# A change to a kernel

A Trainium2 kernel in raw Bass. Each change is traced through the code before it is run; then its result is given, and at the end why.

## The inputs

From the reference program:

~~~python
D_MODEL = 1024
BATCH = 1
SEQ = 512
DEPTH = 1
DEC_BATCH = 8
DEC_SEQ = 1
PAST_LEN = 4096
PAGE_SIZE = 128
CHUNK = 128
A_HEADS = 8
A_HEAD_DIM = D_MODEL // A_HEADS
A_WIDTH = A_HEADS * A_HEAD_DIM
B_HEAD_DIM = 64
B_HEADS = D_MODEL // B_HEAD_DIM
B_WIDTH = B_HEADS * B_HEAD_DIM
W_LORA = 64
A_LORA = 64
G_LORA = 128
SHIFT_WIDTH = 3 * B_WIDTH + W_LORA + A_LORA + G_LORA
OFF_U = 0
OFF_V = A_WIDTH
OFF_SHIFT = 2 * A_WIDTH
OFF_GATE_A = OFF_SHIFT + SHIFT_WIDTH
OFF_GATE_B = OFF_GATE_A + D_MODEL
IN_COLS = OFF_GATE_B + D_MODEL
N_GROUPS = 4
EXPERTS_PER_GROUP = 8
N_EXPERTS = N_GROUPS * EXPERTS_PER_GROUP
TOP_K = 2
D_EXPERT = 256
RMS_EPS = 1e-6
LN_EPS = 1e-5
GN_EPS = 64e-5
kernel_name = 'hybrid_sgu_rwkv7_hmoe_step'
~~~

The reference program's inputs, by name, type and shape:

~~~text
x_prompt: float32 [1, 512, 1024]
x_sample: float32 [8, 1, 1024]
state_wkv: float32 [1, 8, 16, 64, 64]
state_shift: float32 [1, 8, 3328]
norm_mix_w: float32 [1, 1024]
w_in: float32 [1, 1024, 7424]
sgu_ln_w: float32 [1, 8, 128]
sgu_ln_b: float32 [1, 8, 128]
sgu_w_s: float32 [1, 8, 128, 128]
sgu_b: float32 [1, 8, 128]
rwkv_mu: float32 [1, 3328]
w_lora_up: float32 [1, 64, 1024]
w_bias: float32 [1, 1024]
a_lora_up: float32 [1, 64, 1024]
a_bias: float32 [1, 1024]
g_lora_up: float32 [1, 128, 1024]
k_k: float32 [1, 1024]
k_a: float32 [1, 1024]
r_k: float32 [1, 16, 64]
lnx_w: float32 [1, 16, 64]
lnx_b: float32 [1, 16, 64]
proj_a: float32 [1, 1024, 1024]
proj_b: float32 [1, 1024, 1024]
w_out: float32 [1, 1024, 1024]
norm_ffn_w: float32 [1, 1024]
router_group: float32 [1, 1024, 4]
router_group_bias: float32 [1, 4]
router_expert: float32 [1, 1024, 32]
router_expert_bias: float32 [1, 32]
moe_w_gate: float32 [1, 32, 1024, 256]
moe_w_up: float32 [1, 32, 1024, 256]
moe_w_down: float32 [1, 32, 256, 1024]
norm_final_w: float32 [1024]
~~~

## The kernel

This version passes the check below. Parts that the changes do not touch are left out, as marked.

~~~python
import math
from collections import namedtuple
from contextlib import ExitStack
import concourse.bass as bass
from concourse import mybir
F32 = mybir.dt.float32
I32 = mybir.dt.int32
ALU = mybir.AluOpType
ACT = mybir.ActivationFunctionType
AX = mybir.AxisListType
P = 128
D = 1024
NK = D // P
# ... lines 14 to 17 left out
NT = TP // P
HD = 64
# ... lines 20 to 35 left out
CAP = P // 2
# ... lines 37 to 54 left out
    def __init__(self, eng, sem, base=0):
        self.eng, self.sem, self.n, self.base = eng, sem, 0, base
# ... lines 57 to 70 left out
        step.did(eng.scalar_tensor_tensor(out=t, in0=t, scalar=-0.5, in1=x, op0=ALU.mult, op1=ALU.mult))
        step.wait()
        step.did(eng.scalar_tensor_tensor(out=y, in0=t, scalar=1.5, in1=y, op0=ALU.add, op1=ALU.mult))
# ... lines 74 to 79 left out
    start, rows = VEC[name]
# ... lines 81 to 83 left out
    def sem(name):
        sems.append(nc.alloc_semaphore(name))
        return sems[-1]
# ... lines 87 to 95 left out
        step.did(eng.affine_select(out=view, in_=view, compare_op=op, fill=fill, base=base,
                                   pattern=pattern, channel_multiplier=cm))
# ... lines 98 to 111 left out
        rows = m.causal[HD * half:HD * (half + 1), :]
# ... lines 113 to 132 left out
    step.did(eng.scalar_tensor_tensor(out=out, in0=diff[:, :], scalar=mu, in1=cols[:, 1:T + 1],
                                      op0=ALU.mult, op1=ALU.add))
    step.wait()
def first_rows(eng, m, pair, own, sem):
    other = slice(HD, P) if own.start == 0 else slice(0, HD)
    which = own.start // HD
# ... lines 139 to 142 left out
    eng.tensor_tensor(m.L[own, pair, which, 0:CH], m.kk[own, pair, 0:CH], first, ALU.mult).then_inc(sem, 1)
# ... lines 144 to 187 left out
def product(eng, bank, w, x, first=True, last=True):
    for k in range(NK // 2):
        ins = eng.matmul(bank[:, 0:TH], w[:, k, :], x[:, k, :], start=(first and k == 0), stop=(last and k == NK // 2 - 1),
                         skip_group_check=True)
# ... lines 192 to 208 left out
def phase_inputs(nc, m, a):
    ctx, sb, ps, sem = open_phase(nc)
    with ctx:
# ... lines 212 to 214 left out
        before = [sb(f"rk_before{e}", [P, T]) for e in range(2)]
# ... lines 216 to 227 left out
        rows = m.k_flat[:, 0:P]
# ... lines 229 to 256 left out
        s_pi, s_ex, s_norm_used, s_first = (sem("f_" + n) for n in ("pi", "ex", "norm_used", "first"))
# ... lines 258 to 270 left out
        def _(eng):
# ... lines 272 to 295 left out
            for s in range(1, RKV_SETS):
# ... lines 297 to 300 left out
                if s >= 4 and s % 3 == 1:
# ... lines 302 to 304 left out
                    eng.wait_ge(s_first, 8 * 2 * (s // 3))
# ... lines 306 to 340 left out
        def _(eng):
            def turn_x(at, j):
# ... lines 343 to 347 left out
                for h in range(2):
                    if at >= 2:
                        eng.wait_ge(s_xe, 2 * (at - 2) + h + 1)
                    for k in range(4):
                        kk = 4 * h + k
# ... lines 353 to 357 left out
            eng.transpose(psv[:, 0:NVEC], rows[0:NVEC, :], m.ident[0:NVEC, 0:NVEC]).then_inc(s_vt, 1)
# ... lines 359 to 447 left out
        def _(eng):
# ... lines 449 to 463 left out
            for j in range(2, NT):
                eng.activation(x_tile[j], x_tile[j], ACT.Copy, scale=rstd[:, j:j + 1]).then_inc(s_scaled_late, 1)
            def turned(s):
                eng.wait_ge(s_prod, 7 * s + 1)
                if s >= 2:
                    eng.wait_ge(s_mixed, 2 * (s - 2) + 2)
                eng.activation(cols[s % 2][0][:, late], bank_x[:, 0:TH], ACT.Copy).then_inc(s_t1, 1)
            for n in range(2):
                eng.wait_ge(s_lp, n + 1)
                eng.activation(split(xcols[:, n, 1:T + 1]), halves(psl[n]), ACT.Copy).then_inc(s_le, 1)
# ... lines 474 to 476 left out
                if n == 0:
                    eng.activation(m.lora_in[0:HD, :], xs[0:HD, 0, :], ACT.Tanh).then_inc(s_lora, 1)
                    eng.activation(m.lora_in[HD:P, :], xs[HD:P, 0, :], ACT.Copy).then_inc(s_lora, 1)
# ... lines 480 to 492 left out
            def kept_sums(p):
                eng.wait_ge(s_bo, p + 1)
                eng.activation(split(ta[p % 2][:, :]), halves(psz), ACT.Copy).then_inc(s_bo_read, 1)
# ... lines 496 to 513 left out
            def roots(p):
                eng.wait_ge(s_ln, p + 1)
                eng.activation(at_pair(m.bonus, p), at_pair(m.bonus, p), ACT.Exp, scale=-0.5).then_inc(s_rn, 1)
            def exponentials(p):
                eng.wait_ge(s_scan, p + 1)
                eng.activation(m.pi[:, p, :], m.cum[:, p, 1:CH + 1], ACT.Exp, scale=-1.0).then_inc(s_pi, 1)
                eng.wait_ge(s_pi, p + 1)
                eng.activation(m.cum[:, p, 0:CH + 1], m.cum[:, p, 0:CH + 1], ACT.Exp).then_inc(s_ex, 1)
            def shifted(s, e):
                c = at_row(s % 3, s // 3 * 2 + e)
                mu, src = vec(m, "rwkv_mu")[:, c:c + 1], cols[s % 2][e]
# ... lines 525 to 531 left out
                eng.activation(before[e][:, 1:TP], src[:, 1:TP], ACT.Copy, scale=mu).then_inc(s_before, 1)
            def first_block(s):
                eng.wait_ge(s_prod, 7 * s + 3)
                eng.activation(cols[s % 2][0][:, early], bank_x[:, 0:TH], ACT.Copy).then_inc(s_xf, 1)
# ... lines 536 to 571 left out
        def _(eng):
# ... lines 573 to 578 left out
            def columns(at, j):
                n = P if j < NT else TS
                for h in range(2):
                    eng.wait_ge(s_xt, 2 * at + h + 1)
                    w = vec(m, "norm_mix_w")[:, 4 * h:4 * h + 4].unsqueeze(2).to_broadcast([P, 4, n])
                    src = psx[2 * (at % 2) + h][:, 0:4 * n].rearrange("p (k t) -> p k t", t=n)
                    eng.tensor_tensor(m.xT[:, 4 * h:4 * h + 4, j * P:j * P + n], src, w, ALU.mult).then_inc(s_xe, 1)
# ... lines 586 to 767 left out
def phase_chunks(nc, m, a):
    ctx, sb, ps, sem = open_phase(nc)
    with ctx:
# ... lines 771 to 801 left out
        def b64(ap, at=0):
# ... lines 803 to 972 left out
        def _(eng):
            def exponentials(c):
                if c > 1:
                    eng.wait_ge(s_bk, c * 4 - 4)
                eng.activation(pi[:, :, :], running(c, 1, CH + 1), ACT.Exp, scale=-1.0).then_inc(s_pi, 1)
                eng.wait_ge(s_pi, c)
                eng.activation(running(c, 0, CH + 1), running(c, 0, CH + 1), ACT.Exp).then_inc(s_px, 1)
            eng.activation(V[:, 1, :].rearrange("p (b n) -> p b n", b=TS), m.lw_sample[:, :, :].rearrange("p n b -> p b n"),
                           ACT.Exp).then_inc(s_lw, 1)
            for n, t in ((0, m.r), (2, m.k), (3, m.v), (4, m.kk), (5, m.br)):
                eng.activation(V[:, n, :].rearrange("p (b n) -> p b n", b=TS), t[:, :, TP:T].rearrange("p n b -> p b n"),
                               ACT.Copy).then_inc(s_lw, 1)
            eng.wait_ge(s_sh, 1)
            eng.activation(sh[:, :, :], bank[1][2][0:3 * NSH, 0:3 * P].rearrange("r (n c) -> r n c", n=3), ACT.Copy)\
               .then_inc(s_sh_e, 1)
            eng.wait_ge(s_sv, 1)
            eng.activation(m.sv[:, :, :], bank[1][3][:, 0:6 * HD].rearrange("p (n j) -> p n j", n=6), ACT.Copy)\
               .then_inc(s_sv_e, 1)
            for c in range(NC):
                for g in range(G):
                    eng.wait_ge(s_zt[g], c + 1)
                    eng.activation(Z[:, grp(g), :], b64(bank[g][0]), ACT.Copy).then_inc(s_z1[g], 1)
                for g in range(G):
                    if c:
                        eng.wait_ge(s_st[g], c)
                        eng.wait_ge(s_y[g], c)
                        eng.activation(wv[lo, grp(g), 0, :], st[lo, grp(g), :], ACT.Copy).then_inc(s_s0[g], 1)
                for g in range(G):
                    eng.wait_ge(s_tk[g], c + 1)
                    eng.activation(bkt[:, grp(g), :], b4(bank[g][2]), ACT.Copy).then_inc(s_bkt[g], 1)
                eng.wait_ge(s_tb[1], c + 1)
                eng.activation(wv[hi, grp(1), 0, :], b64(bank[1][3])[hi], ACT.Copy).then_inc(s_v_e[1], 1)
                eng.activation(wv[lo, grp(1), 1, :], b64(bank[1][3])[lo], ACT.Copy).then_inc(s_v_e[1], 1)
                for lv in range(NL):
                    if lv < NL - 1:
                        for g in range(G):
                            eng.wait_ge(s_z[g], c * (NL - 1) + lv + 1)
                            eng.activation(Z[:, grp(g), :], b64(bank[g][2]), ACT.Copy).then_inc(s_z_e[g], 1)
                    if lv == 2:
                        for g in range(G):
                            eng.wait_ge(s_rhs[g], c + 1)
                            eng.activation(rh[:, grp(g), :], b64(bank[g][0]), ACT.Copy).then_inc(s_rh_e[g], 1)
                    for g in range(G):
                        eng.wait_ge(s_x[g], c * NL + lv + 1)
                        eng.activation(X[:, grp(g), :], b64(bank[g][3]), ACT.Copy).then_inc(s_x_e[g], 1)
                    if lv == 0 and c + 1 < NC:
                        exponentials(c + 1)
                    if lv == 3:
                        for g in range(G):
                            eng.wait_ge(s_ry[g], c + 1)
                            eng.activation(m.r[:, grp(g), tokens(c)], b64(bank[g][0], GP * HD), ACT.Copy).then_inc(s_rh_e[g], 1)
                for g in range(G):
                    eng.wait_ge(s_u[g], c + 1)
                    eng.activation(wv[lo, grp(g), 0, :], b64(bank[g][2])[lo], ACT.Copy).then_inc(s_u_e[g], 1)
            for g in range(G):
                eng.wait_ge(s_fin, g + 1)
                eng.activation(sto[:, grp(g), :], b4(bank[g][2])[0:HD], ACT.Copy).then_inc(s_sto, 1)
# ... lines 1030 to 1155 left out
def phase_gating(nc, m, a):
    ctx, sb, ps, sem = open_phase(nc)
    with ctx:
# ... lines 1159 to 1197 left out
        def _(eng):
            for t, src in ((lnw, a["sgu_ln_w"]), (lnb, a["sgu_ln_b"])):
                eng.dma_start(t[:, :], row(src)).then_inc(s_row, 16)
# ... lines 1201 to 1219 left out
        def _(eng):
            def turn_v(h):
# ... lines 1222 to 1225 left out
                for c in range(NT):
                    eng.transpose(pst[:, c * P:(c + 1) * P], gv[:, h % 2, c * P:(c + 1) * P], m.ident[:, :])
                eng.transpose(psx[0:TS, 0:P], gv[:, h % 2, TP:T], m.ident[:, :]).then_inc(s_t, 1)
            def spatial(h):
# ... lines 1230 to 1234 left out
                eng.transpose(psw[:, 0:TS], vns[0:TS, h * P:(h + 1) * P], m.ident[0:TS, 0:TS]).then_inc(s_sp, 1)
# ... lines 1236 to 1290 left out
        def _(eng):
            def root(h):
# ... lines 1293 to 1296 left out
                eng.activation(rstd[:, :], lnv[:, :], ACT.Exp, scale=-0.5).then_inc(s_rs, 1)
            for h in range(NP + 1):
# ... lines 1299 to 1302 left out
                eng.activation(tile_a(h)[:, late], bank_x[:, 0:TH], ACT.Copy).then_inc(s_t1, 1)
# ... lines 1304 to 1312 left out
        def _(eng):
# ... lines 1314 to 1337 left out
            def turned(c):
                return pst[:, c * P:(c + 1) * P] if c < NT else psx[0:TS, 0:P]
            def rows(c):
                return P if c < NT else TS
            def moments(h):
                eng.wait_ge(s_t, h + 1)
                for c in range(NT + 1):
                    step.did(eng.bn_stats(st[0:rows(c), c, :], turned(c)))
# ... lines 1346 to 1351 left out
            def centred(h):
                if h == 0:
                    eng.wait_ge(s_row, 32)
                for c in range(NT + 1):
                    step.did(eng.scalar_tensor_tensor(out=turned(c), in0=turned(c), scalar=mv[0:rows(c), c, 0:1],
                                                      in1=lnw[0:rows(c), h * P:(h + 1) * P], op0=ALU.subtract, op1=ALU.mult))
            def normed(h):
                eng.wait_ge(s_rs, h + 1)
                step.wait()
                for c in (NT, *range(NT)):
                    out = vn[:, c, :] if c < NT else vns[:, h * P:(h + 1) * P]
                    ins = eng.scalar_tensor_tensor(out=out, in0=turned(c), scalar=rstd[0:rows(c), c:c + 1],
# ... lines 1364 to 1427 left out
def load_set(eng, m, a, i):
    kind, pair = GATES_AHEAD[i]
    stage_b, proj = pair >= NP // 2, kind == "branch"
    src = (a["proj_b"] if stage_b else a["proj_a"]) if proj else a["w_in"]
    first = (0 if proj else OFF_GB if stage_b else OFF_GA) + pair % (NP // 2) * 2 * P
    eng.dma_start(m.w_set[:, i % SETS], w_cols(src, slice(first, first + 2 * P))).then_inc(m.s_set[i % SETS], 16)
def phase_merge(nc, m, a):
    ctx, sb, ps, sem = open_phase(nc)
    with ctx:
# ... lines 1437 to 1446 left out
        psl = m.psA
        psn = [ps(f"mg_psn{n}", [P, 512]) for n in range(2)]
        psq = ps("mg_psq", [P, 512])
        turned, means, squares = psq[:, 0:HD], psq[:, HD:2 * HD], psq[:, 2 * HD:3 * HD]
# ... lines 1451 to 1501 left out
        def _(eng):
# ... lines 1503 to 1520 left out
            def sample_turned():
                for rows in (lo, hi):
                    last = eng.matmul(turned[rows, :], m.ys[rows, :], m.ident[rows, rows], start=True, stop=True)
# ... lines 1524 to 1583 left out
            for h in range(2):
                for k in range(NK // 2):
                    last = eng.matmul(m.psA[:, h, :], m.mg[:, k, 0:P], m.w_out_lo[:, k, h * 512:(h + 1) * 512],
                                      start=(k == 0), stop=False, skip_group_check=True)
            last.then_inc(m.s_low0, 1)
        @block.scalar
        def _(eng):
            def inverse_root(p):
# ... lines 1592 to 1597 left out
                eng.activation(var[:, p % 2, :], var[:, p % 2, :], ACT.Exp, scale=-0.5).then_inc(s_rs, 1)
                if p == 2:
                    eng.wait_ge(s_lns, 1)
                    eng.activation(vars_[:, :, :], vars_[:, :, :], ACT.Exp, scale=-0.5).then_inc(s_rss, 1)
            for i in range(1, n_sets):
# ... lines 1603 to 1610 left out
                eng.activation(dst[:, 0, late], bank_x[:, 0:TH], ACT.Copy).then_inc(s_t1, 1)
# ... lines 1612 to 1618 left out
                if p < NP:
# ... lines 1620 to 1622 left out
                    eng.activation(split(og[:, p % 3, :]), halves(psl), ACT.Copy).then_inc(s_og, 1)
                    eng.wait_ge(s_og, p + 1)
                    eng.activation(ogs[:, p, :], og[:, p % 3, TP:T], ACT.Copy).then_inc(s_ogs, 1)
# ... lines 1626 to 1638 left out
        def _(eng):
# ... lines 1640 to 1669 left out
            def sample_rows():
                eng.wait_ge(s_yst, 1)
                eng.tensor_copy(y_sample.rearrange("p n b -> p b n"), turned.rearrange("p (b n) -> p b n", b=TS))\
# ... lines 1673 to 1814 left out
def load_gate_up(eng, m, a, x, expert, halved=False):
    for half, sem in enumerate(m.s_gate_up[x][:1 + halved]):
        rows = slice(half * NK // 2, (half + 1) * NK // 2) if halved else slice(0, NK)
        for n, src in enumerate((a["moe_w_gate"], a["moe_w_up"])):
            eng.dma_start(m.wgu[x][:, n, rows, :],
                          src[0, bass.ds(expert, 1)].rearrange("a (p k) f -> p (a k) f", p=P)[:, rows, :]).then_inc(sem, 16)
# ... lines 1821 to 1827 left out
def phase_tail(nc, m, a):
    ctx, sb, ps, sem = open_phase(nc)
    NTT = NT + 1
    NL = NG + NE
    with ctx:
# ... lines 1833 to 1837 left out
        xn = sb("tl_xn", [P, NTT, D])
# ... lines 1839 to 1871 left out
        hT = sb("ex_hT", [P, 2, DE // P, CAP])
        lists_in = sb("ro_lists_in", [P, 4 * NTT * NE])
        picked = sb("ro_picked", [P, 2, P])
        want = sb("ro_want", [P, NTT, 2])
        warm = sb("ex_warm", [P, 1])
        fms = sb("fi_ms", [P, NTT])
        deviation = sb("fi_deviation", [P, NTT])
        f_eps = sb("fi_eps", [P, 1])
        psA = m.psA
        psB = m.psv
        psT = ps("tl_psT", [P, 2, 512])
        psC = ps("tl_psC", [P, 2, 512])
        psr, psl = psC[:, 0, :], psC[:, 1, :]
        pso = (psA, psB)
        psg = (psA[:, 0, :], psA[:, 1, :])
        psd = (psB[:, 0, :], psB[:, 1, :])
# ... lines 1888 to 1895 left out
        xg = xn[:, 2:4, :]
        xgT = xn[:, 0:2, :].rearrange("p a (k s) -> p a k s", s=P)
        yo = xn[:, 4, :].rearrange("p (x c) -> p x c", x=2)
        slots, trial, marks = (t[:, NK * T - 2 * NE:NK * T] for t in m.wide)
        trial, marks = (t.rearrange("p (t e) -> p t e", e=NE) for t in (trial, marks))
        mine = sg[:, :, :].rearrange("p n s -> p (n s)")[:, 0:6 * NE].rearrange("p (t c e) -> p t c e", c=2, e=NE)
# ... lines 1902 to 1908 stand in the diff
        work = to_x.rearrange("p (c t e) -> p c t e", c=2, e=NE)
        at_list_x = to_x.rearrange("p (c t q) -> p c t q", c=2, q=2 * EXTRA)
        as_slot = lambda flat: flat.rearrange("p (n k f) -> p n k f", n=2, f=DE)
        m.wgu += [as_slot(m.w_lo[:, :]), as_slot(m.mg_flat[:, 0:2 * NK * DE]), as_slot(w_hi[:, :])]
# ... lines 1913 to 1920 left out
        square_out = {0: xn[:, 1, :], NT: xn[:, 1, :], 1: xn[:, 2, :], 2: xn[:, 3, :], 3: xnT_all[:, 0:D]}
        s_x = [sem(f"o_in{j}") for j in range(NTT)]
        s_tok = [sem(f"o_tok{j}") for j in range(NTT)]
        s_keep = [sem(f"o_keep{j}") for j in range(NTT)]
        (s_w, s_o, s_os, s_lo, s_x2, s_sq, s_ms, s_xn, s_t1, s_t2, s_ts, s_te, s_te2, s_tes, s_r, s_lg, s_rts, s_zero,
         s_step) = (sem("o_" + n) for n in ("w", "o", "os", "lo", "x2", "sq", "ms", "xn", "t1", "t2", "ts", "te", "te2",
                                            "tes", "r", "lg", "rts", "zero", "step"))
        s_io, s_mb, s_rank, s_pick, s_slot, s_tot, s_listed, s_need, s_over, s_listed_x, s_d, s_e, s_exp, s_passes = \
            (sem("g_" + n) for n in ("io", "mb", "rank", "pick", "slot", "tot", "listed", "need", "over", "listed_x", "d",
# ... lines 1930 to 1935 stand in the diff
        s_fy = [sem(f"f_y{j}") for j in range(NTT)]
        s_fx, s_gf, s_diag, s_fp, s_fs, s_fsq, s_dev, s_gain, s_root, s_fo, s_rows, s_out = \
            (sem("f_" + n) for n in ("x", "gf", "diag", "p", "s", "sq", "dev", "gain", "root", "o", "rows", "out"))
        size = [P] * NT + [TS]
        order = (0, NT, 1, 2, 3)
        at = {j: i for i, j in enumerate(order)}
        nth_of = {j: i + 1 for i, j in enumerate(order)}
        groups = ((0, NT), (1, 2), (3,))
        halves_of = (slice(0, CAP), slice(CAP, P))
# ... lines 1945 to 1952 left out
        def _(eng):
# ... lines 1954 to 1960 left out
            eng.wait_ge(s_t2, nth_of[1])
            for j in range(2):
                eng.wait_ge(s_keep[j], 16)
            eng.wait_ge(s_xn, nth_of[1])
# ... lines 1965 to 1975 left out
            eng.wait_ge(s_xn, NTT)
# ... lines 1977 to 2002 left out
            for j, s_from, count in ((NT, s_rows, 1), (0, s_fo, 1), (1, s_fo, 2), (3, s_rows, 2), (2, s_fo, 3)):
                eng.wait_ge(s_from, count)
# ... lines 2005 to 2010 left out
        def _(eng):
            eng.iota(pr[:, :], [[-1, NE]], base=NE, channel_multiplier=0, allow_small_or_imprecise_dtypes=True).then_inc(s_io, 1)
            eng.iota(nth[:, :], [[1, EXTRA]], base=0, channel_multiplier=0, allow_small_or_imprecise_dtypes=True).then_inc(s_io, 1)
            eng.iota(slots, [[1, CAP]], base=0, channel_multiplier=0, allow_small_or_imprecise_dtypes=True).then_inc(s_io, 1)
# ... lines 2015 to 2024 left out
            def scatter(x, rows):
                eng.indirect_dma_start(out=m.d_y2, out_offset=bass.IndirectOffsetOnAxis(ap=rows, axis=0),
                                       in_=yo[:, x, :], in_offset=None, bounds_check=4 * PITCH - 1, oob_is_err=False)\
# ... lines 2028 to 2031 left out
            for j in range(NTT):
                eng.wait_ge(s_tok[j], 16)
            eng.wait_ge(s_list, 1)
# ... lines 2035 to 2037 left out
            eng.wait_ge(s_list, 2)
# ... lines 2039 to 2051 left out
            with eng.Fori(0, n) as q:
                eng.wait_ge(s_now, q * 2 + 1)
                eng.sem_inc(s_gate, 1)
                eng.indirect_dma_start(out=xg[0:CAP, 0, :], out_offset=None, in_=m.d_tok,
                                       in_offset=bass.IndirectOffsetOnAxis(ap=gidx_now[0:CAP, 0:1], axis=0),
# ... lines 2057 to 2063 left out
        def _(eng):
            def out_part(j, part):
                w = w_parts[part]
                for h in range(2):
                    for k in range(NK // 2):
                        last = eng.matmul(pso[j % 2][:, h, :], m.mg[:, part * NK // 2 + k, j * P:(j + 1) * P],
                                          w[:, k, h * 512:(h + 1) * 512],
                                          start=(part == 0 and k == 0), stop=(part == 1 and k == NK // 2 - 1),
                                          skip_group_check=(j == 0))
                last.then_inc((s_lo, s_o)[part], 1)
            def out_sample():
                for part, w in enumerate(w_parts):
                    for k in range(NK // 2):
                        for q in range(4):
                            last = eng.matmul(psl[32 * q:32 * q + TS, 0:256], m.mg[:, part * NK // 2 + k, TP:T],
                                              w[:, k, q * 256:(q + 1) * 256], start=(part == 0 and k == 0),
                                              stop=(part == 1 and k == NK // 2 - 1), tile_position=(0, 32 * q),
                                              skip_group_check=True)
                last.then_inc(s_os, 1)
            def turn_tile(j):
                eng.wait_ge(s_x2, nth_of[j])
                if j:
                    eng.wait_ge(s_te, j)
                for k in range(4):
                    last = eng.transpose(psT[:, 0, k * P:(k + 1) * P], x2w[:, j, k * P:(k + 1) * P], m.ident[:, :])
# ... lines 2089 to 2091 left out
                for k in range(4):
                    last = eng.transpose(psT[:, 1, k * P:(k + 1) * P], x2w[:, j, (4 + k) * P:(5 + k) * P], m.ident[:, :])
                last.then_inc(s_t2, 1)
            def turn_sample():
                eng.wait_ge(s_x2, nth_of[NT])
                for k in range(NK):
                    last = eng.transpose(turned_s[:, k, :], x2s[0:TS, k * P:(k + 1) * P], m.ident[0:TS, 0:TS])
# ... lines 2099 to 2109 left out
            def rank_tile(j):
                n, i = size[j], at[j]
                return eng.matmul(ranks_of[:, i, :], m.below[0:n, :], member[0:n, i, :], start=(i == 0), stop=False,
                                  skip_group_check=True)
            def count_tile(j):
                n, i = size[j], at[j]
                return eng.matmul(ranks_of[:, i + 1:NTT + 1, :], m.ones[0:n, :],
                                  member[0:n, i, :].unsqueeze(1).to_broadcast([n, NTT - i, NE]), start=False, stop=False,
# ... lines 2118 to 2127 stand in the diff
                    for rows in halves_of:
                        last = eng.matmul(psl[rows, 256:256 + 2 * NE], at_slot[0:n, at[j], c, :], at_list[0:n, at[j], c, :],
                                          start=False, stop=False, skip_group_check=True)
                return last
# ... lines 2132 to 2152 left out
            count_tile(0)
# ... lines 2154 to 2157 left out
            count_tile(NT)
            list_tile(0)
            list_tile(NT)
            eng.wait_ge(s_mb, 2)
            for j in (1, 2):
                rank_tile(j)
# ... lines 2164 to 2186 stand in the diff
                                         m.ident[:, :])
                last.then_inc(s_t, 1)
            def gate_up(x, at, slots_of, out, loaded, second_half):
                w = m.wgu[x].rearrange("p n k (h f) -> p k n h f", h=2)
                for kk in range(NK):
                    if kk == 0:
                        eng.wait_ge(m.s_gate_up[x][0], loaded)
                    if kk == NK // 2 and second_half is not None:
                        eng.wait_ge(m.s_gate_up[x][1], second_half)
                    for h, rows in enumerate(halves_of):
                        last = eng.matmul(psg[out][rows, 0:DE].rearrange("s (n f) -> s n f", n=2),
                                          xgT[:, at, kk, slots_of], w[:, kk, :, h, :], start=(kk == 0), stop=(kk == NK - 1))
                last.then_inc(s_gu, 1)
            def turn_h(out):
                eng.transpose(psh[:, 0:P], sg[:, out, :], m.ident[:, :]).then_inc(s_ht, 1)
            def down(x, out):
                for kk in range(DE // P):
                    for h, rows in enumerate(halves_of):
                        last = eng.matmul(psd[out][rows, :], hT[:, out, kk, :], m.wd[x][:, kk, h * 512:(h + 1) * 512],
                                          start=(kk == 0), stop=(kk == DE // P - 1))
                last.then_inc(s_down, 1)
            def turn_pair(p):
                eng.wait_ge(s_in[p % 2], 16 * (p // 2 + p % 2))
                if p > 1:
                    eng.wait_ge(s_xgT, 2 * p)
# ... lines 2212 to 2214 left out
                eng.wait_ge(m.s_down[k % DOWNS], 16 * (k // DOWNS + 1))
                if k >= 2:
                    eng.wait_ge(s_yo, k - 1)
                down(k % DOWNS, k % 2)
# ... lines 2219 to 2228 stand in the diff
                    down_block(k - 1)
                eng.wait_ge(s_h, k + 1)
                if k:
                    eng.wait_ge(s_hte, k)
# ... lines 2233 to 2235 left out
                if k == 4:
                    eng.wait_ge(s_over, 1)
                    for j in range(NTT):
                        for c in range(2):
                            for rows in halves_of:
                                last = eng.matmul(psl[rows, 320:320 + 2 * EXTRA], at_slot_x[0:size[j], c, at[j], :],
                                                  at_list_x[0:size[j], c, at[j], :],
                                                  start=False, stop=False, skip_group_check=True)
                    last.then_inc(s_listed_x, 1)
            down_block(NE - 1)
            with eng.Fori(0, n) as q:
                eng.wait_ge(s_xgT, q * 2 + (NE + 2))
                eng.wait_ge(s_h, q + NE)
                gate_up(SPARE, 0, halves_of[0], 0, q * 32 + 160, q * 32 + 32)
# ... lines 2250 to 2258 left out
            def kept(ps2, j):
                for h in range(2):
                    eng.matmul(ps2[:, h, :], m.ident[:, :], fx[:, j, h * 512:(h + 1) * 512], start=True, stop=False,
                               skip_group_check=True)
            def combined(ps2, j):
                eng.wait_ge(s_fy[j], 16)
                for c in range(2):
                    for h in range(2):
                        last = eng.matmul(ps2[:, h, :], diag[:, j, c, :], fy[j // 2][:, j % 2, c, h * 512:(h + 1) * 512],
                                          start=False, stop=(c == 1), skip_group_check=True)
# ... lines 2269 to 2272 left out
            kept(psA, 0)
            eng.wait_ge(s_yo, n + NE)
            kept(psB, 1)
            eng.wait_ge(s_xgT, n * 2 + (NE + 2))
            kept(psT, 2)
            combined(psA, 0)
            combined(psB, 1)
            combined(psT, 2)
        @code.scalar
        def _(eng):
            def square(j):
                n, i = size[j], nth_of[j]
# ... lines 2285 to 2288 left out
            def store(j):
                n, i = size[j], nth_of[j]
                eng.wait_ge(s_xn, i)
                eng.dma_start(m.d_tok[j * P:j * P + n, :], xn[0:n, j, :]).then_inc(s_tok[j], 16)
                eng.dma_start(m.d_x2[j * P:j * P + n, :], x2(j)).then_inc(s_keep[j], 16)
            def evacuate(j, half, s_from, s_to):
# ... lines 2295 to 2297 left out
                eng.activation(xnT[:, j % 2, 4 * half:4 * half + 4, :], psT[:, half, :].rearrange("p (k t) -> p k t", t=P),
                               ACT.Copy).then_inc(s_to, 1)
# ... lines 2300 to 2310 left out
            store(2)
            evacuate(2, 0, s_t1, s_te)
            evacuate(2, 1, s_t2, s_te2)
            eng.wait_ge(s_r, 2)
            square(3)
# ... lines 2316 to 2326 stand in the diff
            eng.activation(top[:, 1, :], top[:, 1, :], ACT.Exp).then_inc(s_exp, 1)
            eng.activation(warm[:, :], ms[:, 0:1], ACT.Silu)
            def silu(out, scale):
                eng.activation(sg[:, out, :], psg[out][:, 0:P], ACT.Silu, scale=scale).then_inc(s_sg, 1)
            def hidden(out):
                eng.activation(hT[:, out, :, :], psh[:, 0:P].rearrange("p (k s) -> p k s", s=CAP), ACT.Copy).then_inc(s_hte, 1)
            eng.wait_ge(s_list, 2)
# ... lines 2334 to 2339 stand in the diff
                    eng.wait_ge(s_t, turned_at(k) + 1)
                    rows(turned_at(k) % 2)
                eng.wait_ge(s_ht, k + 1)
                hidden(k % 2)
                if k == NE // 2:
# ... lines 2345 to 2355 left out
            summed = {NT: fxs, 0: flat(psA[:, :, :]), 1: flat(psB[:, :, :]), 2: flat(psT[:, :, :]), 3: fx[:, 3, :]}
            def square_final(i):
# ... lines 2358 to 2367 left out
                eng.activation(deviation[:, i:i + 1], fms[:, i:i + 1], ACT.Sqrt, bias=f_eps[:, 0:1], scale=1.0 / D).then_inc(s_dev, 1)
            def scale_final(i, nth):
                eng.wait_ge(s_gain, nth)
                eng.wait_ge(s_root, i + 1)
                eng.activation(gained[final[i]], gained[final[i]], ACT.Copy, scale=rstd[0:size[final[i]], i:i + 1]).then_inc(s_rows, 1)
            eng.activation(warm[:, :], f_eps[:, 0:1], ACT.Sqrt)
# ... lines 2374 to 2382 left out
        def _(eng):
# ... lines 2384 to 2388 left out
            eng.memset(f_eps[:, :], RMS_EPS)
# ... lines 2390 to 2410 left out
            def weighted(j):
                n = size[j]
                eng.wait_ge(s_x2, nth_of[j])
                eng.tensor_tensor(xn[0:n, j, :].rearrange("s (k p) -> s p k", p=P), x2(j).rearrange("s (p k) -> s p k", k=NK),
                                  gf[0:n, :].rearrange("s (p k) -> s p k", k=NK), ALU.mult).then_inc(s_xn, 1)
            def choose(group):
                first, count = at[group[0]], len(group)
                here = slice(first, first + count)
# ... lines 2419 to 2425 left out
                eng.wait_ge(s_lg, first + count)
                w32, b4, b32, most = trial[:, 0:count, :], q4[:, 0:count, :], marks[:, 0:count, :], mx[:, 0:count]
                def pick(src, best, order_of, scratch, width, out, op):
                    full = [P, count, width]
                    do(eng.tensor_reduce(best, src, AX.X, ALU.max))
                    if count == 1:
                        do(eng.scalar_tensor_tensor(out=scratch[:, 0, :], in0=src[:, 0, :], scalar=best, in1=order_of,
                                                    op0=ALU.is_ge, op1=ALU.mult))
                    else:
                        do(eng.tensor_tensor(scratch, src, best.unsqueeze(2).to_broadcast(full), ALU.is_ge))
                        do(eng.tensor_tensor(scratch, scratch, order_of.unsqueeze(1).to_broadcast(full), ALU.mult))
                    do(eng.tensor_reduce(most, scratch, AX.X, ALU.max))
                    do(eng.tensor_tensor(out, scratch, most.unsqueeze(2).to_broadcast(full), op))
                pick(lg[:, :, 0:NG], pg[:, here], pr[:, NE - NG:NE], b4, NG, b4, ALU.is_lt)
                by_group = lambda ap: ap.rearrange("p t (g e) -> p t g e", g=NG)
                for n in range(count):
# ... lines 2442 to 2445 left out
                pick(w32, top[:, 0, here], pr[:, :], b32, NE, oh[:, 0, here, :], ALU.is_equal)
                do(eng.scalar_tensor_tensor(out=w32, in0=oh[:, 0, here, :], scalar=-3e38, in1=w32, op0=ALU.mult, op1=ALU.add))
                pick(w32, top[:, 1, here], pr[:, :], b32, NE, oh[:, 1, here, :], ALU.is_equal)
                eng.tensor_tensor(member[:, here, :], oh[:, 0, here, :], oh[:, 1, here, :], ALU.add).then_inc(s_mb, 1)
                for c in range(2):
                    step.did(eng.tensor_tensor(at_list[:, here, c, 0:NE], oh[:, c, here, :],
                                               val[:, c, here].unsqueeze(2).to_broadcast([P, count, NE]), ALU.mult))
                for i in range(first, first + count):
                    step.did(eng.tensor_scalar(at_list[:, i, :, NE:2 * NE], oh[:, :, i, :], rstd[:, i:i + 1], None, ALU.mult))
            def place(first, last):
                count = last - first
                there = slice(first, last)
                for c in range(2):
                    step.did(eng.tensor_tensor(mine[:, 0:count, c, :], oh[:, c, there, :], ranks_of[:, there, :], ALU.mult))
                step.wait()
                do(eng.tensor_reduce(rk[:, :, there].rearrange("p c t -> p t c"), mine[:, 0:count, :, :], AX.X, ALU.add))
                full = [P, 2, CAP]
# ... lines 2463 to 2469 left out
            def pick(first, last):
                here = slice(first, last)
                do(eng.scalar_tensor_tensor(out=want[:, here, :], in0=ranks_of[:, here, 0:2], scalar=1.0, in1=member[:, here, 0:2],
                                            op0=ALU.add, op1=ALU.mult))
# ... lines 2474 to 2485 stand in the diff
            add(0)
            weighted(0)
            add(NT)
            weighted(NT)
# ... lines 2490 to 2497 left out
            eng.wait_ge(s_tok[NT], 16)
            eng.wait_ge(s_r, 1)
            choose(groups[0])
            eng.wait_ge(s_sq, 3)
# ... lines 2502 to 2507 stand in the diff
            add(3)
# ... lines 2509 to 2523 stand in the diff
            step.wait()
            eng.tensor_scalar(gidx[:, 0:NE // 2], gidx[:, 0:NE // 2], -1 - PITCH, None, ALU.bitwise_and).then_inc(s_list, 1)
            eng.tensor_tensor(gx[:, :, :], logits[:, :, 0:NG], pg[:, :].unsqueeze(2).to_broadcast([P, NTT, NG]), ALU.subtract)\
               .then_inc(s_d, 1)
            eng.tensor_tensor(top[:, 1, :], top[:, 1, :], top[:, 0, :], ALU.subtract).then_inc(s_e, 1)
            for h, rows in enumerate(halves_of):
# ... lines 2530 to 2532 left out
            eng.sem_inc(s_list, 1)
            eng.wait_ge(s_tot, 1)
            eng.tensor_scalar(need[:, :], totals, float(CAP - 1), None, ALU.add).then_inc(s_need, 1)
# ... lines 2536 to 2538 left out
            def result(out):
                eng.tensor_copy(yo[:, out, :], psd[out]).then_inc(s_yo, 1)
# ... lines 2541 to 2553 left out
            def extras():
                shift = CAP.bit_length() - 1
# ... lines 2556 to 2566 left out
            def overflow_lists():
                shift = CAP.bit_length() - 1
                do(eng.tensor_copy(rki[:, :, :], rk[:, :, :]))
                step.did(eng.tensor_scalar(blk[:, :, :], rki[:, :, :], shift, None, ALU.logical_shift_right))
                do(eng.tensor_scalar(spot[:, :, :], rki[:, :, :], CAP - 1, None, ALU.bitwise_and))
# ... lines 2572 to 2584 left out
                slots64 = [P, 2, NTT, CAP]
# ... lines 2586 to 2588 left out
            def extra_indices():
# ... lines 2590 to 2592 left out
                for h, rows in enumerate(halves_of):
# ... lines 2594 to 2598 left out
            def diagonals():
                eng.wait_ge(s_gu, NE - 4)
                for d, j in enumerate((0, 1, 2)):
                    for c in range(2):
                        step.did(eng.tensor_scalar(diag[:, d, c, :], m.ident[:, :], m.weight[:, c, at[j]:at[j] + 1], None, ALU.mult))
# ... lines 2604 to 2606 left out
            for k in range(NE):
                eng.wait_ge(s_sg, k + 1)
                product(k % 2, slot_rs[:, k:k + 1])
                if turned_at(k):
                    eng.wait_ge(s_t, turned_at(k) + 1)
                    turned(turned_at(k) % 2)
# ... lines 2613 to 2625 left out
            with eng.Fori(0, n) as q:
                eng.tensor_copy(rs_now[:, :], slot_rs[:, bass.ds(q + NE, 1)])
                eng.tensor_copy(gidx_now[0:CAP, :], xidx[0:CAP, bass.ds(q + 1, 1)]).then_inc(s_now, 1)
# ... lines 2629 to 2637 left out
                turned(0)
# ... lines 2639 to 2652 left out
            def scaled(i):
                j = final[i]
                eng.wait_ge(s_root, i + 1)
                eng.scalar_tensor_tensor(out=by_half(gained[j]), in0=(psA, psB, psT)[j][:, :, :], scalar=rstd[:, i:i + 1],
# ... lines 2657 to 2690 left out
def build(nc, a):
# ... lines 2692 to 2701 left out
    with whole:
# ... lines 2703 to 2715 left out
        m.ident, m.below, m.ones = (sb(n, [P, P]) for n in ("ident", "below", "ones"))
# ... lines 2717 to 2726 left out
        with mixer:
# ... lines 2728 to 2741 left out
            with rwkv:
                m.k_flat, m.kk_flat, m.br_flat, m.v_flat = (sb(n + "_all", [P, NP * T]) for n in ("k", "kk", "br", "v"))
                m.k, m.kk, m.br, m.v = (t.rearrange("p (n t) -> p n t", t=T)
# ... lines 2745 to 2754 left out
                m.psv = across.enter_context(nc.psum_tensor("psv", [P, 2, 512], F32))
# ... lines 2756 to 2775 left out
            m.psA = across.enter_context(nc.psum_tensor("tl_psA", [P, 2, 512], F32))
# ... lines 2777 to 2801 left out
~~~

## The check

Each version is built for the chip and then run in the instruction-level simulator with its race detector on. The run must end, and the outputs must be finite and agree with the reference within bounds. A version can fail by a data race, a semaphore race, a deadlock, NaN or inf, wrong values, a read of memory that it has not written, or a refusal by the build. The simulator fills memory that was never written with NaN and refuses most reads of bytes that still belong to an earlier tile.

## Change 1, to the kernel above

~~~diff
--- before.py
+++ after.py
@@ -1902,7 +1902,7 @@
         to_slot, to_x = x2s[:, 0:2 * NTT * CAP], x2s[:, 2 * NTT * CAP:2 * NTT * (CAP + NE)]
         at_slot = to_slot.rearrange("p (t c s) -> p t c s", c=2, s=CAP)
         early_picked = hT[:, :, :, :].rearrange("p x k s -> p x (k s)")
-        picks = (early_picked[:, 0, :], early_picked[:, 1, :], picked[:, 0, :], picked[:, 1, :], early_picked[:, 0, :])
+        picks = (picked[:, 0, :], picked[:, 1, :], early_picked[:, 0, :], early_picked[:, 1, :], picked[:, 0, :])
         at_list = lists_in[:, :].rearrange("p (t c e) -> p t c e", c=2, e=2 * NE)
         past = to_slot[:, 0:EXTRA * NE].rearrange("p (q e) -> p q e", e=NE)
         at_slot_x = to_slot.rearrange("p (c t s) -> p c t s", c=2, s=CAP)
@@ -1930,6 +1930,7 @@
                                      "e", "exp", "passes"))
         s_in = [sem(f"e_x{n}") for n in range(2)]
         s_y = [sem(f"e_y{n}") for n in range(2)]
+        s_first, s_first_t = [sem(f"e_first{e}") for e in range(2)], sem("e_first_t")
         (s_list, s_list_x, s_t, s_xgT, s_gu, s_sg, s_h, s_ht, s_hte, s_down, s_yo, s_now, s_gate, s_gu_free, s_d_free) = \
             (sem("e_" + n) for n in ("list", "list_x", "t", "xgT", "gu", "sg", "h", "ht", "hte", "d", "yo", "now", "gate",
                                      "gu_free", "d_free"))
@@ -2118,10 +2119,17 @@
                                   skip_group_check=True)
             def first_rows_of(j):
                 n = size[j]
-                for kk in range(NK):
-                    last = eng.matmul(psA[:, kk // 4, (kk % 4) * P:(kk % 4 + 1) * P], xn[0:n, j, kk * P:(kk + 1) * P],
-                                      picks[at[j]][0:n, :], start=(j == 0 and kk % 4 == 0), stop=(j == 3), skip_group_check=True)
+                for e in range(2):
+                    for h, rows in enumerate(halves_of):
+                        last = eng.matmul(psA[rows, e, :], picks[at[j]][0:n, e * CAP:(e + 1) * CAP], xn[0:n, j, h * 512:(h + 1) * 512],
+                                          start=(j == 0), stop=(j == 3), skip_group_check=True)
                 return last
+            def turn_first(e):
+                eng.wait_ge(s_first[e], 1)
+                for q in range(4):
+                    last = eng.transpose((psT, psB)[e][:, q // 2, (q % 2) * P:(q % 2 + 1) * P], yo[:, e, q * P:(q + 1) * P],
+                                         m.ident[:, :])
+                last.then_inc(s_first_t, 1)
             def list_tile(j):
                 n = size[j]
                 for c in range(2):
@@ -2164,23 +2172,25 @@
                 last = count_tile(j)
             last.then_inc(s_rank, 1)
             turn_tile(3)
+            eng.wait_ge(s_xn, nth_of[2])
+            eng.wait_ge(s_pick, 1)
+            first_rows_of(0)
             eng.wait_ge(s_lg, 4)
             scores(3).then_inc(s_r, 1)
-            eng.wait_ge(s_xn, NTT)
+            first_rows_of(NT)
             eng.wait_ge(s_pick, 2)
-            for j in (0, NT, 1):
+            for j in (1, 2):
                 first_rows_of(j)
             eng.wait_ge(s_mb, 3)
             rank_tile(3).then_inc(s_rank, 1)
-            first_rows_of(2)
+            eng.wait_ge(s_xn, NTT)
             eng.wait_ge(s_pick, 3)
             first_rows_of(3).then_inc(s_t, 1)
+            turn_first(0)
             eng.wait_ge(s_slot, 2)
             for j in (1, 2, 3):
                 last = list_tile(j)
             last.then_inc(s_listed, 1)
-            eng.wait_ge(s_list, 2)
-            count_tile(3).then_inc(s_tot, 1)
             def turn(at):
                 for kk in range(NK):
                     last = eng.transpose(psT[:, kk // 4, (kk % 4) * P:(kk % 4 + 1) * P], xg[:, at, kk * P:(kk + 1) * P],
@@ -2219,10 +2229,14 @@
             eng.wait_ge(s_te, NT)
             eng.wait_ge(s_te2, NT)
             for k in range(NE):
-                eng.wait_ge(s_xgT, 2 * (k // 2) + 2)
+                eng.wait_ge(s_xgT, 2 * (k // 2) + 2 if k else 1)
                 if k >= 2:
                     eng.wait_ge(s_h, k - 1)
                 gate_up(k % SLOTS, k // 2 % 2, halves_of[k % 2], k % 2, 32 * (k // SLOTS + 1), 32 if k >= HALVED else None)
+                if k == 0:
+                    turn_first(1)
+                    eng.wait_ge(s_list, 2)
+                    count_tile(3).then_inc(s_tot, 1)
                 if turned_at(k):
                     turn_pair(turned_at(k))
                 if k:
@@ -2316,11 +2330,21 @@
             evacuate(3, 0, s_t1, s_te)
             evacuate(3, 1, s_t2, s_te2)
             store(3)
-            def rows(at, src=psT):
-                eng.activation(xgT[:, at, 0:4, :], src[:, 0, :].rearrange("p (k s) -> p k s", s=P), ACT.Copy).then_inc(s_xgT, 1)
+            eng.activation(warm[:, :], f_eps[:, 0:1], ACT.Exp)
+            def place_first(e):
+                eng.wait_ge(s_first_t, e + 1)
+                to = xgT[:, 0, :, e * CAP:(e + 1) * CAP].rearrange("p (h q) s -> p q h s", h=2)
+                for b in range(2):
+                    last = eng.activation(to[:, 2 * b:2 * b + 2], (psT, psB)[e][:, b, 0:2 * P].rearrange("p (q h s) -> p q h s", q=2, h=2),
+                                          ACT.Copy)
+                last.then_inc(s_xgT, 1)
+            def rows(at):
+                eng.activation(xgT[:, at, 0:4, :], psT[:, 0, :].rearrange("p (k s) -> p k s", s=P), ACT.Copy).then_inc(s_xgT, 1)
             eng.wait_ge(s_t, 1)
             eng.wait_ge(s_tok[0], 16)
-            rows(0, psA)
+            eng.wait_ge(s_tok[NT], 16)
+            eng.activation(yo[:, 0, :], psA[:, 0, :], ACT.Copy).then_inc(s_first[0], 1)
+            place_first(0)
             eng.wait_ge(s_d, 1)
             eng.activation(gx[:, :, :], gx[:, :, :], ACT.Exp).then_inc(s_exp, 1)
             eng.wait_ge(s_e, 1)
@@ -2334,6 +2358,8 @@
             for k in range(NE):
                 eng.wait_ge(s_gu, k + 1)
                 silu(k % 2, slot_rs[:, k:k + 1])
+                if k == 0:
+                    place_first(1)
                 if k == 26:
                     eng.sem_inc(s_gu_free, 1)
                 if turned_at(k):
@@ -2474,12 +2500,12 @@
                 for i in range(first, last, 2):
                     count = min(2, last - i)
                     full = [P, 2 * count, CAP]
-                    out = (picked if i == 2 else early_picked)[:, 0:count, :].rearrange("p i (e s) -> p (i e) s", e=2)
+                    out = (early_picked if i == 2 else picked)[:, 0:count, :].rearrange("p i (e s) -> p (i e) s", e=2)
                     ranks = want[:, i:i + count, :].rearrange("p i e -> p (i e)").unsqueeze(2).to_broadcast(full)
                     eng.scalar_tensor_tensor(out=out, in0=slots.unsqueeze(1).to_broadcast(full), scalar=1.0, in1=ranks,
                                              op0=ALU.add, op1=ALU.is_equal).then_inc(s_pick, 1)
-            def turned(at, src=psT):
-                eng.tensor_copy(xgT[:, at, 4:8, :], src[:, 1, :].rearrange("p (k s) -> p k s", s=P)).then_inc(s_xgT, 1)
+            def turned(at):
+                eng.tensor_copy(xgT[:, at, 4:8, :], psT[:, 1, :].rearrange("p (k s) -> p k s", s=P)).then_inc(s_xgT, 1)
             eng.wait_ge(m.s_rt, 80)
             eng.tensor_tensor(m.rt[:, :, :], m.rt[:, :, :], vec(m, "norm_ffn_w").unsqueeze(2).to_broadcast([P, NK, NL]),
                               ALU.mult).then_inc(s_rts, 1)
@@ -2502,6 +2528,7 @@
             weighted(2)
             stats(2, 4)
             eng.wait_ge(s_rank, 1)
+            pick(0, 2)
             place(0, 2)
             eng.wait_ge(s_r, 2)
             choose(groups[1])
@@ -2509,15 +2536,14 @@
             weighted(3)
             stats(4, NTT)
             eng.wait_ge(s_rank, 2)
-            pick(0, 4)
+            pick(2, 4)
             eng.wait_ge(s_r, 3)
             choose(groups[2])
             eng.wait_ge(s_rank, 3)
             pick(4, NTT)
             place(2, NTT)
             eng.wait_ge(s_t, 1)
-            eng.wait_ge(s_tok[0], 16)
-            turned(0, psA)
+            eng.tensor_copy(yo[:, 1, :], psA[:, 1, :]).then_inc(s_first[1], 1)
             eng.wait_ge(s_listed, 1)
             for h, rows in enumerate(halves_of):
                 step.did(eng.tensor_scalar(gidx[rows, 0:NE // 2], lists[rows, h::2], float(EMPTY), None, ALU.add))
~~~

### Trace

1. Hunks in order.
   - `picks` swaps `picked` and `early_picked` for tiles at[0..4].
   - New semaphores `s_first[0..1]` and `s_first_t`.
   - `first_rows_of` now writes `psA[rows, e, :]` with picks stationary and `xn` moving. `turn_first(e)` transposes `yo[:, e, :]` into psT (e=0) or psB (e=1).
   - On the PE, the first rows are spread around `scores(3)`, `turn_first(0)` is added, and `count_tile(3)` moves into k == 0.
   - The loop wait on `s_xgT` becomes 1 at k = 0, and `turn_first(1)` follows `gate_up(0)`.
   - Scalar gets a warm Exp, a `psA` bank 0 copy to `yo[:, 0]`, `place_first(0)`, and `place_first(1)` after `silu(0)`.
   - Vector `pick` swaps buffers and is called as (0,2), (2,4), (4,5). The bank 1 copy to `yo[:, 1]` replaces `turned(0, psA)`, and the vector's `s_tok[0]` wait goes.

2. Do picks match their writers? `pick(0,2)` has i=0 and writes `picked` (s_pick 1). `pick(2,4)` has i=2 and writes `early_picked` (2). `pick(4,5)` writes `picked[:, 0]` (3). The tuple reads picked 0, picked 1, early 0, early 1, picked 0. The last write overwrites what `first_rows_of(0)` read; vector waits `s_rank` 3, carried by `rank_tile(3)`, which the PE issues later, and the Trainium skill's TensorE page states that matmuls complete in program order. Closed.

3. Is the new product legal and correct? Stationary is [n,64], moving is [n,512], and output is 64 partitions at 0 or 64 of bank e. `start=(j == 0)` occurs once per (e, h), each in its own bank and quadrant pair, so no start clears another group (the PSUM page's zero region). Order 0, NT, 1, 2, 3 ends with stop at 3. Result: partition h*64+s, bank e, column f holds slot s of expert e, feature h*512+f.

4. Does the turn give the old `xgT` layout? For q = 0..3 the transpose puts feature h*512+q*128+p at partition p, column (q % 2)*128 + h*64+s, in bank q//2. `to` maps kk = h*4+q, and b = 0, 1 takes q = 2b, 2b+1; both sides are [128,2,2,64]. Expert e lands at columns e*64..e*64+63, which is what `halves_of[k % 2]` reads. The values are right.

5. Is psA free when tile 0 starts? The PE waits `s_xn` at nth_of[2] = 4. `weighted(2)` waits `s_x2` 4, so tile 2's sum in psA has been taken. psB is written by `turn_first(1)` after `s_xn` 5, so tile 3 is through as well. psT: scalar evacuates tile 3 before its `yo` copy, which raises `s_first[0]`. All three hold.

6. Are `yo` and `xgT` bytes free? `yo` is `xn[:, 4, :]`. Its readers are `first_rows_of(NT)`, covered by `s_t` 1, and the store, covered by `s_tok[NT]`: scalar waits it in the diff, vector earlier at `eng.wait_ge(s_tok[NT], 16)`. `xgT[:, 0]` is `xn[:, 0]`; scalar waits `s_tok[0]`. Vector's later writes there follow PE work that followed scalar's place. No overlap found.

7. Does anything wait in a circle? PE needs `s_pick` 1 before `scores(3)`; vector gives it after `s_rank` 1, ahead of `s_r` 3. `s_pick` 2 also precedes `s_r` 3. `turn_first(0)` needs scalar, which needs `s_t` 1. Vector waits `s_tot` after `s_list` 2; the PE reaches `count_tile(3)` after `gate_up(0)` (needs `s_xgT` 1 and its weights) and `s_first[1]`, which vector raised before `s_listed`. No cycle in the printed lines.

8. PSUM banks after k = 0: `gate_up(0)` writes psA bank 0 after scalar's copy (s_first[0] then s_xgT 1). `gate_up(1)` writes bank 1 after `turn_first(1)` waited `s_first[1]`. `down_block(0)` writes psB at k = 1, behind the wait for `s_xgT` 2, which is intended to mean `place_first(1)` has finished.

9. Does `s_xgT` 2 still mean that? Formerly `gate_up(0)` waited 2, both contributions of pair 0. Now it waits 1, so pair 0's second increment, from `place_first(1)`, is open while the PE goes on through k = 0. The next statement is `if turned_at(k): turn_pair(turned_at(k))`. In `turn_pair`, only `if p > 1` waits `s_xgT` at 2p; p = 1 waits only `s_in[1]` 16. `turned_at` itself is left out.

10. Which k turns pair 1? Scalar shows no `rows(1)` before its loop, and `gate_up(2)` waits 4, so it is k = 0 or 1. The wait of 2p in `turn_pair` helps judge: at k = 2p-2 or 2p-1, `gate_up` has already waited 2p and the wait would be idle; at k = 2p-3 `gate_up` waited only 2p-2 and it does work. That fits pair 2 at k = 1, hence pair 1 at k = 0. This is an inference, not a printed line.

11. Run k = 0 with pair 1 there. Semaphore is at 1. PE issues `turn_first(1)`, `count_tile(3)`, `turn_pair(1)`, raising `s_t` to 2. Scalar: `silu(0)` raises `s_sg` to 1, then `place_first(1)`, then `rows(1)`. Vector: waits `s_sg` 1, runs `product(0)`, waits `s_t` 2, then `turned(1)` increments `s_xgT`. Nothing makes vector wait for `place_first(1)`: `s_sg` 1 is before it and `s_t` 2 comes from the PE. So 1 → 2 can come from vector's `turned(1)`, and the PE's wait for 2 at k = 1 can pass with expert 1's rows unplaced. PE's `s_h` 1 comes from vector's product and the `s_hte` wait comes only after `gate_up(1)`, so neither covers it.

12. If pair 1 were turned at k = 1 instead, `gate_up(1)`'s wait for 2 would precede `turn_pair(1)` and the ambiguity would vanish. Everything else traced holds. The forecast is that the weakened k = 0 wait leaves `s_xgT` 2 reachable by two different increments, a semaphore race, with the hidden `turned_at` as the doubt.

Verdict before the run: it fails with a semaphore race (chance of passing: 40 in 100).

### Result

The version passed the check. It also gave the right result on a Trainium2 chip.

## Why change 1 passed

A near version failed with a semaphore race:

~~~text
SemaphoreRace: PE (I-10360) waits for semaphore $188 e_first >= 1, which can be met by DVE (I-12162) (incremented it to 1) and also by Activation (I-11656) (incremented it to 2): on hardware the wait may pass after either.
~~~

From that version to this one:

~~~diff
--- before.py
+++ after.py
@@ -1931,5 +1931,5 @@
         s_in = [sem(f"e_x{n}") for n in range(2)]
         s_y = [sem(f"e_y{n}") for n in range(2)]
-        s_first, s_first_t = sem("e_first"), sem("e_first_t")
+        s_first, s_first_t = [sem(f"e_first{e}") for e in range(2)], sem("e_first_t")
         (s_list, s_list_x, s_t, s_xgT, s_gu, s_sg, s_h, s_ht, s_hte, s_down, s_yo, s_now, s_gate, s_gu_free, s_d_free) = \
             (sem("e_" + n) for n in ("list", "list_x", "t", "xgT", "gu", "sg", "h", "ht", "hte", "d", "yo", "now", "gate",
@@ -2126,5 +2126,5 @@
                 return last
             def turn_first(e):
-                eng.wait_ge(s_first, e + 1)
+                eng.wait_ge(s_first[e], 1)
                 for q in range(4):
                     last = eng.transpose((psT, psB)[e][:, q // 2, (q % 2) * P:(q % 2 + 1) * P], yo[:, e, q * P:(q + 1) * P],
@@ -2331,4 +2331,5 @@
             evacuate(3, 1, s_t2, s_te2)
             store(3)
+            eng.activation(warm[:, :], f_eps[:, 0:1], ACT.Exp)
             def place_first(e):
                 eng.wait_ge(s_first_t, e + 1)
@@ -2343,7 +2344,6 @@
             eng.wait_ge(s_tok[0], 16)
             eng.wait_ge(s_tok[NT], 16)
-            eng.activation(yo[:, 0, :], psA[:, 0, :], ACT.Copy).then_inc(s_first, 1)
+            eng.activation(yo[:, 0, :], psA[:, 0, :], ACT.Copy).then_inc(s_first[0], 1)
             place_first(0)
-            place_first(1)
             eng.wait_ge(s_d, 1)
             eng.activation(gx[:, :, :], gx[:, :, :], ACT.Exp).then_inc(s_exp, 1)
@@ -2359,4 +2359,6 @@
                 eng.wait_ge(s_gu, k + 1)
                 silu(k % 2, slot_rs[:, k:k + 1])
+                if k == 0:
+                    place_first(1)
                 if k == 26:
                     eng.sem_inc(s_gu_free, 1)
@@ -2542,5 +2544,5 @@
             place(2, NTT)
             eng.wait_ge(s_t, 1)
-            eng.tensor_copy(yo[:, 1, :], psA[:, 1, :]).then_inc(s_first, 1)
+            eng.tensor_copy(yo[:, 1, :], psA[:, 1, :]).then_inc(s_first[1], 1)
             eng.wait_ge(s_listed, 1)
             for h, rows in enumerate(halves_of):
~~~

The place where it could most easily have broken is the handover of `psA` to `turn_first`. Two engines fill `yo`: scalar copies bank 0 and vector copies bank 1, each after `s_t` 1, and nothing orders those copies against each other.

The near version counted both on one semaphore and waited `eng.wait_ge(s_first, e + 1)`. Its message names the result: the PE wait for `e_first >= 1` could be met by DVE's increment or by Activation's. That wait value is `turn_first(0)`'s, so vector's copy alone could release a transpose of `yo[:, 0, :]`.

Here `s_first` is a pair, and `eng.wait_ge(s_first[e], 1)` can be met only by the copy of half `e`. The rule, from the message, is that a wait must not be reachable by either of two unordered increments.

The other place is `s_xgT`, which reaches 1 by `place_first(0)` and should reach 2 by `place_first(1)`. If pair 1 is turned at k = 1, the PE has already waited for 2 and vector's `turned(1)` comes later. The body of `turned_at` is not printed, so k = 1 is likely, inferred from the simulator pass.

The trace in hindsight. Step 10 went wrong. It took the guard in `if p > 1: eng.wait_ge(s_xgT, 2 * p)` as evidence that the wait must do work, and so placed pair 1 at k = 0. A redundant wait is legal code, and the guard has another reading: before the change pair 0 came from `psA`, so pair 1 had no earlier pair's `psT` data to wait for. Step 11 is sound only under that placement, and step 12 itself says k = 1 removes the ambiguity, yet the forecast chose the fault.

No printed line showed k = 0, so the suspicion should have stayed open instead of deciding the forecast.

The trace did say who raises each half of `s_first`: step 5 gives `s_first[0]` to scalar's `yo` copy, and step 7 gives `s_first[1]` to vector. It did not go on to ask whether each of those waits can be met by one increment only, the question it put to `s_xgT`. The two `then_inc` lines and `eng.wait_ge(s_first[e], 1)` were printed, and they close the hazard the near run shows. The bank, layout and buffer findings of steps 2 to 6 and 8 stand.

To carry over. When a change splits a copy between two engines, check that each consumer's wait can be met only by the copy it reads; and do not let a placement inferred from a possibly redundant wait decide a race.
